# A change to a kernel

A Trainium2 kernel in raw Bass. Each change is traced through the code before it is run; then its result is given, and at the end why.

## The inputs

From the reference program:

~~~python
D_MODEL = 1024
BATCH = 1
SEQ = 256
DEPTH = 2
D_MIX = D_MODEL
D_GROUP = D_MIX // 4
HEAD_DIM = 64
RET_HEADS = D_GROUP // HEAD_DIM
ML_HEADS = D_GROUP // HEAD_DIM
CHUNK = 128
S5_CH = 16
S5_GROUPS = D_GROUP // S5_CH
S5_STATE = 64
HY_ORDER = 2
HY_EMB = 33
HY_BANDS = (HY_EMB - 1) // 2
HY_FFN = 64
HY_FAST_DECAY = 0.3
HY_SLOW_DECAY = 1.5
HY_TARGET = 1e-2
SHORT_CONV = 3
D_FF = 2816
N_EXPERTS = 8
TOP_K = 2
D_FF_EXPERT = 3584
ROPE_BASE = 10000.0
EPS = 1e-5
DN_ALPHA = (2 * DEPTH) ** 0.25
DN_BETA = (8 * DEPTH) ** -0.25
N_DENSE = (DEPTH + 1) // 2
N_MOE = DEPTH // 2
RET_COLS = 4 * D_GROUP
S5_COLS = D_GROUP
HY_COLS = (HY_ORDER + 1) * D_GROUP
ML_COLS = 4 * D_GROUP + 4 * ML_HEADS
D_IN = RET_COLS + S5_COLS + HY_COLS + ML_COLS
kernel_name = "hybrid_parallel_heads_encoder"
~~~

The reference program's inputs, by name, type and shape:

~~~text
x: float32 [1, 256, 1024]
ln_in_w: float32 [1024]
ln_in_b: float32 [1024]
w_in: float32 [2, 1024, 3088]
w_out: float32 [2, 1024, 1024]
ret_gn_w: float32 [2, 256]
s5_a_re: float32 [2, 2, 16, 64]
s5_a_im: float32 [2, 2, 16, 64]
s5_log_dt: float32 [2, 2, 16]
s5_b_re: float32 [2, 16, 64, 16]
s5_b_im: float32 [2, 16, 64, 16]
s5_c_re: float32 [2, 2, 16, 16, 64]
s5_c_im: float32 [2, 2, 16, 16, 64]
s5_d: float32 [2, 256]
s5_w_glu: float32 [2, 256, 256]
hy_conv_w: float32 [2, 3, 768]
hy_conv_b: float32 [2, 768]
hy_w1: float32 [2, 33, 64]
hy_b1: float32 [2, 64]
hy_w2: float32 [2, 64, 64]
hy_b2: float32 [2, 64]
hy_w3: float32 [2, 64, 1024]
hy_freq: float32 [2, 64]
hy_bias: float32 [2, 2, 256]
ml_conv_w: float32 [2, 3, 512]
ml_conv_b: float32 [2, 512]
ml_gate_b: float32 [2, 4, 4]
ml_gn_w: float32 [2, 256]
ln1_w: float32 [2, 1024]
ln1_b: float32 [2, 1024]
ln2_w: float32 [2, 1024]
ln2_b: float32 [2, 1024]
ffn_w1: float32 [1, 1024, 2816]
ffn_w3: float32 [1, 1024, 2816]
ffn_w2: float32 [1, 2816, 1024]
moe_router: float32 [1, 1024, 8]
moe_w1: float32 [1, 8, 1024, 3584]
moe_w3: float32 [1, 8, 1024, 3584]
moe_w2: float32 [1, 8, 3584, 1024]
~~~

## The kernel

This version passes the check below. Parts that the changes do not touch are left out, as marked.

~~~python
import math
from contextlib import ExitStack
import numpy as np
import concourse.bass as bass
from concourse import mybir
F32 = mybir.dt.float32
F32R = mybir.dt.float32r
I32 = mybir.dt.int32
ALU = mybir.AluOpType
ACT = mybir.ActivationFunctionType
AX = mybir.AxisListType
P = 128
D = 1024
L = 256
TT = L // P
KT = D // P
DEPTH = 2
# ... lines 18 to 25 left out
EPS = 1e-5
ALPHA = (2 * DEPTH) ** 0.25
# ... lines 28 to 30 left out
SLOTS = 4
# ... lines 32 to 34 left out
HS = KT // 2
UPW = 2 * KT * FC
# ... lines 37 to 39 left out
MOE_SLOTS = (2, 3, 0, 1)
# ... lines 41 to 45 left out
WIN_LOADS = ((0, (0, 3)), (1, (8, 9)), (2, (10, 11)), (1, (1, 2)), (2, (6, 7)), (0, (4, 5)))
WOUT_LOADS = ((1, 2), (2, 7))
OUT_ORDER = (3, 2, 0, 1)
TILES = ((0, 1), (1, 0), (0, 1), (1, 0), (0, 1))
# ... lines 50 to 70 left out
def trunk(nc, x, ln, const, par, w_in, w_out, ffn, moe, tab, out):
    ctx = ExitStack()
    with ctx:
        place_of = {}
        def sb(name, shape, dt=F32):
            tensor = ctx.enter_context(nc.sbuf_tensor(name, shape, dt))
            place_of[name] = nc.sbuf_base - 4 * math.prod(shape[1:])
            assert name in ("lead", "over") or place_of[name] % (4 * LINE) == 128
            return tensor
        def sem(name):
            return ctx.enter_context(nc.semaphore(name))
# ... lines 82 to 85 left out
        ring = [sb(f"ring{i}", [P, SLOT]) for i in range(SLOTS)]
        h = sb("h", [P, TT, D])
        lnb = sb("lnb", [P, 2 * D])
        cst = sb("cst", [P, CONST_W])
        pr = sb("pr", [P, PAR_W])
        hT = sb("hT", [P, KT, L])
        ret = sb("ret", [P, 2048])
        vo = sb("vo", [P, -(-TT * VO // LINE) * LINE])
        uT = sb("uT", [P, 2, L])
        cv = sb("cv", [P, 10, L])
# ... lines 96 to 108 stand in the diff
        ex_w2_hi = [over_sb(f"ex_w2_hi{i}", a, 0, [P, 2 * D]) for i, a in enumerate(("spec", "hT"))]
        ex_mid = [over_sb("ex_mid_hi", "cv", 2048, [P, 2, L]), over_sb("ex_mid_lo", "uT", 0, [P, 2, L])]
        assert UPW <= CONST["rot_c"][0] and 2 * KT * P <= PAR["gate_w"][0]
        ex_up_hi = over_sb("ex_up_hi", "cst", 0, [P, KT, 2 * FC])
        assert all(place_of[f"ring{i}"] == place_of["ring0"] + 4 * i * SLOT for i in range(SLOTS))
        win = [nc.alloc_sbuf_tensor_at(f"win{i}", [P, MIX], F32, offset=place_of["ring0"] + 4 * i * MIX)
               for i in range(3)]
        ring_lo = [over_sb(f"ring_lo{i}", f"ring{i}", 0, [P, SLOT]) for i in range(SLOTS)]
        ex_x = [[over_sb(f"ex_x{i}_{n}", a, q * KT * P, [P, KT, P]) for q, n in enumerate(("hi", "lo"))]
# ... lines 118 to 124 left out
        place = [over_sb(f"place{i}", "sc", 1536 + i * 256, [P, L]) for i in range(2)]
        bank = [ctx.enter_context(nc.psum_tensor(f"bank{i}", [P, 512], F32)) for i in range(8)]
# ... lines 127 to 166 left out
        def s5_table(i):
            src = ring[3][:, i * 1024:(i + 1) * 1024] if i < 6 else ring[2][:, (i - 2) * 1024:(i - 1) * 1024]
# ... lines 169 to 188 left out
        def sm(a, n):
            return small[:, a:a + n]
        mv = sm(0, 4).rearrange("p (t s) -> p t s", t=2)
        bst = sm(4, 24).rearrange("p (t c s) -> p t c s", t=2, c=2)
        var, rstd = sm(28, 2), sm(30, 2)
        hmean, hvar, hrstd = sm(32, 8), sm(40, 8), sm(48, 8)
        gts = sm(56, 32).rearrange("p (t g) -> p t g", t=2)
        colsb = sm(88, 32)
        emm, den, rden = sm(120, 16), sm(136, 16), sm(152, 16)
# ... lines 198 to 203 stand in the diff
        cmp1 = vo[:, 192:320].rearrange("p (t a b) -> p t a b", t=2, a=8)
        cmp2 = vo[:, 320:448].rearrange("p (t a b) -> p t a b", t=2, a=8)
        rt1 = vo[:, 448:456]
        sil = [sc[:, i * 256:(i + 1) * 256] for i in range(2)]
        mid = sc[:, 512:768]
        alpha_id = sc[:, 768:768 + P]
        acc = ret[:, :].rearrange("p (t d) -> p t d", t=2)
        o = spec[:, :, :, :].rearrange("p s t n -> p s (t n)")
        LAST = ((0, 0), (1, 0), (0, 1), (1, 1))
        LAST_BANK = (6, 7, 4, 5)
        s_id, s_cst, s_par, s_ln = sem("identity_in"), sem("const_in"), sem("params_in"), sem("ln_in")
        s_x = [sem(f"x_in{t}") for t in range(TT)]
# ... lines 216 to 219 left out
        up_in = [sem(f"ex_up_loaded{i}") for i in range(SLOTS)]
        w2_in = [sem(f"ex_w2_loaded{i}") for i in range(SLOTS)]
# ... lines 222 to 227 stand in the diff
            sem("filt_mm"), sem("filt_reduced"), sem("filt_sin"), sem("filt_raw"), sem("filt_windowed"),
            sem("filt_squared"), sem("filt_norm_sum"), sem("filt_norm_sqrt"), sem("filt_plus_minus"),
# ... lines 230 to 234 left out
        pj, u_ev, cv_c, cv_ev, rot_ev, vg_ev, vo_ev, gate_ev, silqk = (
            sem("proj_psum"), sem("u_evac"), sem("conv_centre"), sem("conv_done"), sem("rotary_done"),
            sem("ret_vg_ready"), sem("ml_vo_ready"), sem("gates_ready"), sem("ml_qk_ready"))
        z_tr, z_tm, z_sp, z_pr, z_iv, z_out = (
            sem("hy_z_transposed"), sem("hy_z_tm"), sem("hy_spec_psum"), sem("hy_product"),
            sem("hy_inverse"), sem("hy_z_ready"))
        r_tr, r_qk, r_s, r_st, r_o = (
# ... lines 242 to 253 left out
        d_x, d_uh, d_ul, d_up, d_sil, d_pr, d_mh, d_mid, d_wh, d_dn = (
# ... lines 255 to 257 left out
        q_res = sem("residual_scaled")
# ... lines 259 to 264 left out
        e_p, e_g, e_xg, e_tm, e_t, e_sil, e_mid, e_dn, e_y, e_sc, e_acc = (
# ... lines 266 to 298 left out
        def _(sp):
# ... lines 300 to 304 left out
            def load_win(l, j):
                b, _ = win_use(l, j)
                if j >= 3:
                    before = WIN_LOADS[{3: 1, 4: 2, 5: 0}[j]] if j < 6 else WIN_LOADS[j - 3]
                    sp.wait_ge(pj, 12 * l + POS[before[1][1]] + 1)
                src = w_in[l, j] if j < 6 else w_out[l, j - 6]
                sp.dma_start(win[b][:, :], src).then_inc(win_in[b], 16)
            def load_up(c, chunk):
                s = MOE_SLOTS[c % SLOTS]
                sp.dma_start(ring[s][:, 0:UPW], chunk[:, 0:UPW]).then_inc(up_in[s], 16)
# ... lines 315 to 320 left out
            def load_ln(n):
# ... lines 322 to 326 left out
                elif n:
                    sp.wait_ge(h_ready, 2 * n)
                sp.dma_start(ln_home(n), ln[n]).then_inc(s_ln, 16)
            for t in range(TT):
                sp.dma_start(h[:, t, :], x[t * P:(t + 1) * P, :]).then_inc(s_x[t], 16)
# ... lines 332 to 346 left out
            sp.wait_ge(n_tr, 2)
            load_ln(1)
# ... lines 349 to 355 stand in the diff
            sp.wait_ge(freed, 9)
            load_win(1, 0)
# ... lines 358 to 377 left out
            sp.wait_ge(mix_ready, 8)
# ... lines 379 to 407 left out
            for c in range(2):
                sp.wait_ge(o_ready, 2 + c)
                part = slice(c * 512, (c + 1) * 512)
                sp.dma_start(out[P:2 * P, part], o[:, 1, part]).then_inc(s_out, 16)
            sp.wait_ge(s_out, 16 * 3)
        @block.gpsimd
        def _(po):
            nc.gpsimd.memset(mhalf, -0.5).then_inc(init, 1)
            po.wait_ge(init, 1)
            for n in range(NLN):
# ... lines 418 to 432 left out
                for i, t in enumerate(TILES[n]):
                    po.wait_ge(ln_var, 2 * n + i + 1)
                    nc.gpsimd.tensor_tensor(rstd[:, t:t + 1], var[:, t:t + 1], mhalf[:, 0:1], ALU.pow
                                            ).then_inc(ln_rstd, 1)
        @block.tensor
        def _(pe):
            mm, tr = nc.tensor.matmul, nc.tensor.transpose
            def keep_busy(count, b):
                for _ in range(count):
                    mm(bank[b][:, 384:512], ident, ident, start=True, stop=True)
            def logits(i):
                t = TILES[3][i]
                rw = W("router").rearrange("p (k n) -> p k n", k=KT)
                for k in range(KT):
                    if k % HS == 0:
                        pe.wait_ge(ht_ready, 12 + 2 * i + k // HS + 1)
# ... lines 449 to 454 stand in the diff
                        keep_busy(6, 4)
                    elif n == 3 and i:
# ... lines 457 to 459 left out
                    pe.wait_ge(h_ready, 2 * n + i + 1)
                    for j in range(2):
                        for q in range(4):
                            k = 4 * j + q
                            ins = tr(bank[HT_BANK[n] + 2 * t + j][:, q * P:(q + 1) * P], h[:, t, k * P:(k + 1) * P],
                                     ident)
# ... lines 466 to 474 stand in the diff
                    pe.wait_ge(s_par, 16 * (l + 1))
                    pe.wait_ge(s_pos, 16)
                    mm(pb[0][0:64, 0:L], w1_feat, z_feat, start=True, stop=True).then_inc(f_mm, 1)
                elif k == 1:
                    pe.wait_ge(f_sin, 2 * l + 1)
                    mm(pb[1][0:64, 0:L], W("hy_w12", 64), fx[3], start=True, stop=True).then_inc(f_mm, 1)
# ... lines 481 to 509 left out
            def unit(l, i):
# ... lines 511 to 519 left out
                j, part = next((j, w[1].index(i)) for j, w in enumerate(WIN_LOADS) if i in w[1])
# ... lines 521 to 541 left out
                ins.then_inc(pj, 1)
            def hyena_transposes(l, n):
# ... lines 544 to 546 left out
                else:
                    pe.wait_ge(z_out, 2 * l + 1)
                for t in range(TT):
                    for c in range(2):
                        src = cv[:, c, t * P:(t + 1) * P]
# ... lines 552 to 587 left out
            def ret_scores(l, a):
# ... lines 589 to 592 left out
                if a >= 2:
                    pe.wait_ge(r_st, 4 * l + a - 1)
# ... lines 595 to 598 left out
            def ret_out(l, a):
                pe.wait_ge(r_st, 4 * l + a + 1)
# ... lines 601 to 625 left out
            def ml_scores(l, a):
                o = HD * (a % 2)
                if a == 0:
                    pe.wait_ge(silqk, 2 * l + 2)
                    pe.wait_ge(z_out, 2 * l + 2)
# ... lines 631 to 642 left out
            def ml_out(l, a):
                if a == 0:
# ... lines 645 to 647 left out
                    pe.wait_ge(r_st, 4 * l + 4)
# ... lines 649 to 671 left out
            def s5_y(l, i):
# ... lines 673 to 677 left out
                for n in range(4):
                    d, part = n // 2, n % 2
# ... lines 680 to 691 left out
            done = {}
            def out_product(l, group, b):
# ... lines 694 to 699 left out
                t, hf = b // 2, b % 2
# ... lines 701 to 715 left out
                if n == 3:
                    assert b == OUT_ORDER[sum(done[key] == 4 for key in done if key[0] == l) - 1]
                    ins.then_inc(mix_ready, 1)
# ... lines 719 to 892 left out
            def dense():
                NU = 2 * NC_FF
                def up(u):
                    for w in range(2):
# ... lines 897 to 905 stand in the diff
                    pe.wait_ge(d_mid, 2 * u + 2)
                    w2 = ff_w2 if u < NU - 1 else ff_w2_end
                    for t in range(TT):
                        for hf in range(2):
                            for n, (i, j) in enumerate(SPLIT):
                                ins = mm(bank[2 * t + hf][:, :], ff_mid[i][:, u % 2, t * P:(t + 1) * P],
                                         w2[j][:, hf * 512:(hf + 1) * 512], start=False,
# ... lines 913 to 915 left out
                    ins.then_inc(d_dn, 1)
                for u in range(NU):
# ... lines 918 to 923 stand in the diff
                for k in range(7, 11):
                    pre(1, k)
# ... lines 926 to 942 left out
            mm(bank[5][:, NE:2 * NE], K("before"), sel[:, 1, :], start=False, stop=True).then_inc(q_pos, 1)
            mm(bank[3][:, 0:NE], K("ones"), sel[:, 0, :], start=True, stop=False)
            mm(bank[3][:, 0:NE], K("ones"), sel[:, 1, :], start=False, stop=True).then_inc(q_pos, 1)
# ... lines 946 to 958 left out
            def placing(x):
                pe.wait_ge(e_xg, 4 * (x // 2) + 3)
                if x % 2:
                    pe.wait_ge(e_acc, 4 * (x - 1))
# ... lines 963 to 966 left out
            def scatter(x, q0):
# ... lines 968 to 971 left out
                for q in (q0, q0 + 1):
                    if q >= 2:
                        pe.wait_ge(e_acc, x * 4 + (q - 1))
# ... lines 975 to 978 left out
            def scatter_last(x):
                pe.wait_ge(e_t, x + 1)
                pe.wait_ge(e_acc, 4 * x)
                for (t, hf), b in zip(LAST, LAST_BANK):
                    pe.wait_ge(e_yl, x * 2 + hf + 1)
# ... lines 984 to 987 left out
            def up(g, carried):
                x, c = g // NC_E, g % NC_E
                b = bank[4 + g % 2]
                lo = ring_lo[MOE_SLOTS[g % SLOTS]][:, 0:UPW].rearrange("p (k n) -> p k n", k=KT)
# ... lines 992 to 1009 left out
            def down(g):
# ... lines 1011 to 1017 left out
                lo = ring_lo[MOE_SLOTS[g % SLOTS]]
# ... lines 1019 to 1034 left out
            def all_experts(b):
# ... lines 1036 to 1039 left out
                for i in range(CH):
# ... lines 1041 to 1052 left out
                    elif x < x0 + NE - 1:
                        if c == 7:
                            pe.wait_ge(e_acc, 4 * x)
# ... lines 1056 to 1063 left out
            crowded = pe.value_load(over[0:1, 0:1], min_val=0, max_val=1)
            with pe.If(crowded == 1):
                all_experts(1)
# ... lines 1067 to 1082 stand in the diff
                            bank[HT_BANK[n] + 2 * t + j][:, :].rearrange("p (q n) -> p q n", q=4), ACT.Copy
                            ).then_inc(ht_ready, 1)
# ... lines 1085 to 1090 left out
            def pre(l, k):
# ... lines 1092 to 1095 left out
                elif k in (3, 5):
                    t = (k - 3) // 2
                    ac.wait_ge(f_win, 4 * l + 2 * t + 2)
                    act(fsq[t], filt[:, t], ACT.Square).then_inc(f_sq, 1)
# ... lines 1100 to 1102 left out
                elif k == 11:
                    act(s5v[5], s5v[3], ACT.Abs).then_inc(ach, 1)
                    act(s5v[6], s5v[3], ACT.Sin, scale=TURN).then_inc(c_exp, 1)
                    ac.wait_ge(ach, l + 1)
                    ac.wait_ge(s_pos, 16)
                    act(s5v[7], s5v[5], ACT.Sin, scale=-TURN, bias=K("halfpi")).then_inc(c_exp, 1)
                elif 13 <= k < 21:
# ... lines 1110 to 1119 left out
                    act(b[:, 1], tfr, ACT.Sin, scale=TURN).then_inc(t_tab, 1)
                    act(b[:, 0], tfr, ACT.Abs).then_inc(t_tab, 1)
                    ac.wait_ge(t_tab, 3 * v + 2)
                    act(b[:, 0], b[:, 0], ACT.Sin, scale=-TURN, bias=K("halfpi")).then_inc(t_tab, 1)
# ... lines 1124 to 1126 left out
            def take_unit(l, i):
                b = bank[UNIT_BANK[POS[i]]]
                ac.wait_ge(pj, 12 * l + POS[i] + 1)
                if i == 0:
                    act(uT[:, :, :], b[:, :].rearrange("p (t n) -> p t n", t=2), ACT.Copy).then_inc(u_ev, 1)
                elif i < 6:
                    for q in range(2):
                        t = 2 * (i - 1) + q
                        act(cv[:, t, :], b[:, q * L:(q + 1) * L], ACT.Identity,
                            scale=conv_w[:, t, 1:2], bias=conv_w[:, t, 3:4]).then_inc(cv_c, 1)
# ... lines 1137 to 1148 left out
            def hyena(l, n):
                u = 2 * l + n
                ac.wait_ge(z_tr, u + 1)
                act(sc[:, 0:512], bank[0][:, :], ACT.Copy).then_inc(z_tm, 1)
# ... lines 1153 to 1158 left out
            def ret_qk(l):
                for half in range(2):
                    ac.wait_ge(r_tr, 2 * l + half + 1)
                    act(qkT[:, 2 * half:2 * half + 2, :], bank[4 + half][:, :].rearrange("p (q n) -> p q n", q=2),
                        ACT.Copy).then_inc(r_qk, 1)
            def ml_gates(l, j):
                ac.wait_ge(m_gt, 2 * l + j + 1)
                ac.wait_ge(b_y, 8 * l + 2)
                act(g4[:, 2 * j:2 * j + 2, :], bank[4][0:H, :].rearrange("p (k n) -> p k n", k=2),
                    ACT.Copy).then_inc(m_g4, 1)
            def ml_log(l):
                ac.wait_ge(m_abs, l + 1)
                act(ex, ex, ACT.Exp, scale=-1.0).then_inc(m_exp, 1)
                ac.wait_ge(m_exp, l + 1)
                act(ex, ex, ACT.Ln, bias=1.0).then_inc(m_ln, 1)
# ... lines 1174 to 1176 left out
            def ml_exps(l, a):
# ... lines 1178 to 1181 left out
                for d in range(2):
                    m, n = (0, 1) if d == 0 else (1, 0)
                    col = (d * 2 + m) * H + a
                    act(w[:, 3 * d + 2], c[:, d * L + n * P:d * L + (n + 1) * P], ACT.Exp, scale=-1.0,
                        bias=colsb[:, col:col + 1]).then_inc(m_w, 1)
                    for t in range(TT):
                        col = (d * 2 + t) * H + a
                        act(w[:, 3 * d + t], wmask[:, a % 2, d, t, :], ACT.Exp,
                            bias=colsb[:, col:col + 1]).then_inc(m_w, 1)
# ... lines 1191 to 1196 left out
            def mix_0():
# ... lines 1198 to 1234 left out
                s5_gate(0)
                ml_exps(0, 0)
# ... lines 1237 to 1242 stand in the diff
                take_unit(1, 8)
                take_unit(1, 9)
# ... lines 1245 to 1262 left out
                head_out(2, 4, W("ret_gn"), 0)
                ml_exps(1, 0)
# ... lines 1265 to 1270 stand in the diff
                act(ex_up_hi[:, HS * q:HS * (q + 1), :], wt[:, HS * q:HS * (q + 1), :], ACT.Copy).then_inc(e_uh, 1)
            def ff_up_hi(u, w):
                s, v = ff_use(u // 2)
# ... lines 1274 to 1280 stand in the diff
            evacuate_h(0)
            for l in range(DEPTH):
                if l == 0:
# ... lines 1284 to 1294 stand in the diff
                        if u < 2 * NC_FF - 1:
                            ac.wait_ge(d_up, 2 * u + 1)
                            ff_up_hi(u + 1, 0)
# ... lines 1298 to 1303 left out
                        ac.wait_ge(d_up, 2 * u + 2)
# ... lines 1305 to 1308 left out
                        act(ff_mid[0][:, u % 2, :], mid, ACT.Copy).then_inc(d_mh, 1)
# ... lines 1310 to 1315 left out
                                ac.wait_ge(t_st[q], 16 * 4)
                            ff_w2_hi(u + 1, ff_w2_end)
# ... lines 1318 to 1325 stand in the diff
                ac.wait_ge(e_g, 4 * m + (q + 1))
                for i in range(2):
                    ins = act(ex_x[(2 * m + i) % 3][0][:, 2 * q:2 * q + 2, :],
                              bank[6 + q % 2][:, :].rearrange("p (k e s) -> p k e s", k=2, e=2)[:, :, i, :], ACT.Copy)
                ins.then_inc(e_xh, 1)
            def take_y(x):
                for q in range(2):
# ... lines 1333 to 1336 left out
                    act(y_hi[:, q * 512:(q + 1) * 512], bank[2 * (x % 2) + q][:, :], ACT.Copy).then_inc(e_y, 1)
            def mid_hi(g):
                ac.wait_ge(e_mt, g + 1)
                act(ex_mid[0][:, g % 2, :], bank[4 + g % 2][:, 0:L], ACT.Copy).then_inc(e_mh, 1)
            def all_experts(b):
                x0 = b * NE
                if b:
                    ac.wait_ge(o_ready, 3)
                    ac.wait_ge(up_in[MOE_SLOTS[CH % SLOTS]], 16 * (CH // SLOTS + 1))
# ... lines 1346 to 1350 left out
                for i in range(CH):
# ... lines 1352 to 1359 left out
                    if more:
                        ac.wait_ge(up_in[after], 16 * ((g + 1) // SLOTS + 1))
                        ac.wait_ge(e_uu, 2 * g + 1)
                        split_up(0, after)
                    if not more:
                        ac.wait_ge(w2_in[here], 16 * (g // SLOTS + 1))
                        ac.wait_ge(e_dn, g + 1)
                        for f, done_ in enumerate((e_lh, e_wh)):
                            act(ex_w2_hi[g % 2][:, f * D:(f + 1) * D], ring[here][:, UPW + f * D:UPW + (f + 1) * D],
                                ACT.Copy).then_inc(done_, 1)
# ... lines 1370 to 1373 left out
                    split_up(1, after)
                    ac.wait_ge(w2_in[here], 16 * (g // SLOTS + 1))
                    ac.wait_ge(e_dn, g + 1)
                    act(ex_w2_hi[g % 2][:, :], ring[here][:, UPW:SLOT], ACT.Copy).then_inc(e_wh, 1)
                    if c == 1 and x > x0:
# ... lines 1379 to 1384 stand in the diff
            with ac.If(crowded == 1):
                all_experts(1)
                ac.wait_ge(ln_var, 2 * NLN + 2)
                act(rstd, var, ACT.Sqrt).then_inc(o_sd, 1)
        @block.vector
        def _(ve):
            tt, ts, stt = nc.vector.tensor_tensor, nc.vector.tensor_scalar, nc.vector.scalar_tensor_tensor
            count = [0]
            def link(ins):
                count[0] += 1
                ins.then_inc(dch, 1)
# ... lines 1396 to 1403 stand in the diff
                    ts(var[:, t:t + 1], mv[:, t, 1:2], EPS, None, ALU.add).then_inc(ln_var, 1)
                for i, t in enumerate(TILES[n]):
                    if n or i == 0:
                        stats(i, t)
                    if n == 0 and i == 0:
                        stats(1, TILES[0][1])
                    if i == 0:
                        ve.wait_ge(s_ln, 16 * (n + 1))
                    for c in range(2):
                        part = slice(c * 512, (c + 1) * 512)
                        ins = stt(out=h[:, t, part], in0=src(t, c), scalar=mv[:, t, 0:1], in1=ln_home(n)[:, part],
                                  op0=ALU.subtract, op1=ALU.mult)
                    link(ins)
# ... lines 1417 to 1431 stand in the diff
                    ve.wait_ge(d_dn, 2 * NC_FF)
            def pre_norm(l):
                ve.wait_ge(f_sqrt, l + 1)
                link(nc.vector.reciprocal(rnorm_[l], rnorm_[l]))
            def s5_angle(l):
# ... lines 1437 to 1443 left out
                tt(tf, th, tf, ALU.subtract).then_inc(c_th, 1)
            def pre(l, k):
                fx, filt, pm, rnorm, pb = fx_[l], filt_[l], pm_[l], rnorm_[l], pre_bank[l]
                if k in (0, 1):
# ... lines 1448 to 1455 left out
                    ts(fx[2], fx[2], 3.1415925, -3.1415925, ALU.min, ALU.max).then_inc(f_red, 1)
# ... lines 1457 to 1504 left out
                elif k < 21:
# ... lines 1506 to 1523 left out
                    tt(tfr, ph, kk, ALU.subtract).then_inc(t_ph, 1)
# ... lines 1525 to 1537 left out
            def rotary(l, i):
                t = i - 6
                b = bank[UNIT_BANK[POS[i]]]
                ve.wait_ge(pj, 12 * l + POS[i] + 1)
# ... lines 1542 to 1552 left out
            def gates(l):
                ve.wait_ge(pj, 12 * l + POS[9] + 1)
# ... lines 1555 to 1573 left out
            def hyena_gate(l, n):
# ... lines 1575 to 1579 left out
                dst = cv[:, 0:2, :] if n == 0 else yT[:, 4:6, :]
                tt(dst, cv[:, 0:2, :], cv[:, 2 + 2 * n:4 + 2 * n, :], ALU.mult).then_inc(z_out, 1)
            def head_norm(m, o):
# ... lines 1583 to 1588 left out
                ts(hvar, hvar, 1.0 / HD, EPS, ALU.mult, ALU.add).then_inc(n_var, 1)
# ... lines 1590 to 1595 left out
            def ret_decay(l, a):
# ... lines 1597 to 1602 left out
                ins.then_inc(r_st, 1)
# ... lines 1604 to 1607 left out
            def ml_rows_a(l):
# ... lines 1609 to 1611 left out
                stt(out=ex, in0=f, scalar=-1.0, in1=f, op0=ALU.mult, op1=ALU.max).then_inc(m_abs, 1)
            def ml_rows_b(l):
# ... lines 1614 to 1623 left out
                stt(out=nmrow, in0=acum, scalar=-1.0, in1=crow, op0=ALU.mult, op1=ALU.subtract).then_inc(m_rows, 1)
# ... lines 1625 to 1680 left out
            def s5_tile_scan(l, i):
# ... lines 1682 to 1701 left out
                stt(out=x2[:, 0], in0=T[:, 1], scalar=-1.0, in1=p2[:, 1], op0=ALU.mult, op1=ALU.mult).then_inc(b_x, 1)
# ... lines 1703 to 1838 left out
            def up_lo(g, q, s):
                ve.wait_ge(e_uh, g * 2 + (q + 1))
                half = slice(q * UPW // 2, (q + 1) * UPW // 2)
                hi = ex_up_hi[:, HS * q:HS * (q + 1), :].rearrange("p k n -> p (k n)")
                tt(ring_lo[s][:, half], ring[s][:, half], hi.bitcast(F32), ALU.subtract).then_inc(e_ul, 1)
# ... lines 1844 to 1873 stand in the diff
                        if u == 1:
                            s5_angle(1)
                        ve.wait_ge(d_sil, u + 1)
                        tt(mid, sil[u % 2], bank[4 + u % 2][:, L:2 * L], ALU.mult).then_inc(d_pr, 1)
                        if u < 2 * NC_FF - 1:
                            ff_up_lo(u + 1, 1)
                        ve.wait_ge(d_mh, u + 1)
                        tt(ff_mid[1][:, u % 2, :], mid, ff_mid[0][:, u % 2, :].bitcast(F32), ALU.subtract
# ... lines 1882 to 1893 left out
                    layer_norm(2, lambda t, c: bank[2 * t + c][:, :], dense_done)
                    for k in range(7, 11):
                        pre(1, k)
            lg, sel, el = rt[0], rt[1], rt[2]
            def keep_h_lo(i, t):
# ... lines 1899 to 1905 stand in the diff
            other, own = bc(lg, 2, NE), bc(lg, 3, NE)
            tt(cmp1, other, own, ALU.is_gt)
# ... lines 1908 to 1911 left out
            ts(sel, rt[3], 1.5, None, ALU.is_lt).then_inc(q_sel, 1)
            ve.wait_ge(q_sel, 1)
            ts(rt[4], sel, -4096.0, 4096.0, ALU.mult, ALU.add)
            link(nc.vector.tensor_reduce(rt1[:, 0:2], lg, AX.X, ALU.max))
            tt(el, lg, bc(rt1[:, 0:2], 2, NE), ALU.subtract).then_inc(q_l, 1)
# ... lines 1917 to 1920 left out
            def gates_and_total():
# ... lines 1922 to 1928 left out
                ts(over[:, 0:1], rt1[:, 6:7], P + 0.5, None, ALU.is_gt).then_inc(q_px, 1)
# ... lines 1930 to 1937 left out
            def add(x, q0):
                for q in (q0, q0 + 1):
                    ve.wait_ge(e_sc, x * 4 + (q + 1))
                    part = acc[:, q // 2, (q % 2) * 512:(q % 2 + 1) * 512]
                    stt(out=part, in0=bank[6 + q % 2][:, :], scalar=comb[:, q // 2, x % NE:x % NE + 1], in1=part,
                        op0=ALU.mult, op1=ALU.add).then_inc(e_acc, 1)
# ... lines 1944 to 1951 left out
            def take_y_lo(x):
                for q in range(2):
                    ve.wait_ge(e_y, x * 2 + (q + 1))
                    tt(y_lo[:, q * 512:(q + 1) * 512], bank[2 * (x % 2) + q][:, :],
                       y_hi[:, q * 512:(q + 1) * 512].bitcast(F32), ALU.subtract).then_inc(e_yl, 1)
            def mid_lo(g):
                ve.wait_ge(e_mh, g + 1)
                tt(ex_mid[1][:, g % 2, :], bank[4 + g % 2][:, 0:L], ex_mid[0][:, g % 2, :].bitcast(F32),
                   ALU.subtract).then_inc(e_mid, 1)
            def w2_lo(g):
                s = MOE_SLOTS[g % SLOTS]
                ve.wait_ge(e_wh, g + 1)
                tt(ring_lo[s][:, UPW:SLOT], ring[s][:, UPW:SLOT], ex_w2_hi[g % 2][:, :].bitcast(F32),
                   ALU.subtract).then_inc(e_wl, 1)
            def w2_lo_half(g, f):
# ... lines 1967 to 1971 left out
                part = slice(UPW + f * D, UPW + (f + 1) * D)
                tt(ring_lo[s][:, part], ring[s][:, part], ex_w2_hi[g % 2][:, f * D:(f + 1) * D].bitcast(F32),
                   ALU.subtract).then_inc((e_ll, e_wl)[f], 1)
            def add_last(x, n):
                t, hf = LAST[n]
# ... lines 1977 to 1997 stand in the diff
                take_y_lo(x)
# ... lines 1999 to 2018 stand in the diff
            def all_experts(b):
                x0 = b * NE
                if b:
                    for q in range(2):
                        up_lo(CH, q, MOE_SLOTS[CH % SLOTS])
                prepare(x0 // 2)
                if not b:
# ... lines 2026 to 2033 stand in the diff
                    after = MOE_SLOTS[(g + 1) % SLOTS]
                    more = i < CH - 1
# ... lines 2036 to 2070 left out
            with ve.If(crowded[0] == 1):
                ts(posx, posx, float(P), None, ALU.subtract).then_inc(q_px, 1)
# ... lines 2073 to 2166 left out
        .transpose(1, 0, 2).reshape(P, MIX) for w in WIN_LOADS]) for l in range(DEPTH)])
# ... lines 2168 to 2185 left out
~~~

## The check

Each version is built for the chip and then run in the instruction-level simulator with its race detector on. The run must end, and the outputs must be finite and agree with the reference within bounds. A version can fail by a data race, a semaphore race, a deadlock, NaN or inf, wrong values, a read of memory that it has not written, or a refusal by the build. The simulator fills memory that was never written with NaN and refuses most reads of bytes that still belong to an earlier tile.

## Change 1, to the kernel above

~~~diff
--- before.py
+++ after.py
@@ -96,13 +96,14 @@
         yT = sb("yT", [P, KT, L])
         spec = sb("spec", [P, 2, TT, 512])
         sc = sb("sc", [P, 2048])
-        small = sb("small", [P, 360])
+        small = sb("small", [P, 368])
         over = sb("over", [P, 8], I32)
         def over_sb(name, under, first, shape):
             return nc.alloc_sbuf_tensor_at(name, shape, F32R, offset=place_of[under] + 4 * first)
         xs = f"ring{SPLIT_SLOT}"
         ff_x = [over_sb("ff_x_hi", "hT", 0, [P, KT, L]), over_sb("ff_x_lo", xs, 0, [P, KT, L])]
         ff_up = [over_sb(f"ff_up_{n}", xs, (1 + i) * KT * L, [P, 2, KT, P]) for i, n in enumerate(("hi", "lo"))]
+        ff_up_first = [over_sb(f"ff_up_first_{n}", "ring0", i * KT * L, [P, 2, KT, P]) for i, n in enumerate(("hi", "lo"))]
         ff_w2 = [over_sb(f"ff_w2_{n}", "lnb", i * D, [P, D]) for i, n in enumerate(("hi", "lo"))]
         ff_w2_end = [over_sb(f"ff_w2_end_{n}", "yT", i * D, [P, D]) for i, n in enumerate(("hi", "lo"))]
         ff_mid = [over_sb(f"ff_mid_{n}", "sc", 1024 + i * 512, [P, 2, L]) for i, n in enumerate(("hi", "lo"))]
@@ -198,6 +199,8 @@
         s5v = [sm(168 + 16 * i, 16) for i in range(11)]
         mexp = sm(344, 1)
         mhalf = sm(345, 8)
+        sums = sm(353, 4).rearrange("p (t c) -> p t c", t=2)
+        nmean, squares = sm(357, 2), sm(359, 2)
         rt = [vo[:, 16 * i:16 * i + 16].rearrange("p (t e) -> p t e", t=2) for i in range(8)]
         posx = vo[:, 128:160].rearrange("p (t e) -> p t e", t=2)
         comb = vo[:, 160:192].rearrange("p (t e) -> p t e", t=2)
@@ -222,6 +225,7 @@
         dch, ach, pch = sem("dve_chain"), sem("act_chain"), sem("pool_chain")
         ln_var, ln_rstd, h_ready, ht_ps, ht_ready = (
             sem("ln_var"), sem("ln_rstd"), sem("h_ready"), sem("ht_transposed"), sem("ht_ready"))
+        ln_mean, ln_sq = sem("ln_minus_mean"), sem("ln_squares_summed")
         mix_ready = sem("residual_psum")
         init = sem("init_done")
         f_mm, f_red, f_sin, f_raw, f_win, f_sq, f_sum, f_sqrt, f_pm, f_spm, f_spec = (
@@ -349,7 +353,7 @@
             sp.wait_ge(n_ev, 2)
             sp.wait_ge(z_out, 2)
             sp.dma_start(pr[:, :], par[1]).then_inc(s_par, 16)
-            sp.wait_ge(mix_ready, 4)
+            sp.wait_ge(d_up, 2)
             load_ff(2)
             for i in range(3, NC_FF):
                 load_ff(i)
@@ -449,6 +453,8 @@
                     ins = mm(bank[6][:, t * NE:(t + 1) * NE], hT[:, k, t * P:(t + 1) * P], rw[:, k, :],
                              start=(k == 0), stop=(k == KT - 1))
                 ins.then_inc(q_lg, 1)
+            def scaled_h(t, hf):
+                mm(bank[2 * t + hf][:, :], alpha_id, h[:, t, hf * 512:(hf + 1) * 512], start=True, stop=False)
             def transposes_of_h(n):
                 for i, t in enumerate(TILES[n]):
                     if n == 1 and i:
@@ -466,9 +472,8 @@
                         ins.then_inc(ht_ps, 1)
                     if n == 1:
                         pe.wait_ge(d_id, 1)
-                        for hf in range(2):
-                            mm(bank[2 * t + hf][:, :], alpha_id, h[:, t, hf * 512:(hf + 1) * 512],
-                               start=True, stop=False)
+                        for hf in range(2 - i):
+                            scaled_h(t, hf)
             def pre(l, k):
                 fx, fsq, pm, pb = fx_[l], fsq_[l], pm_[l], pre_bank[l]
                 if k == 0:
@@ -897,9 +902,9 @@
                         pe.wait_ge(d_ul, 2 * u + w + 1)
                         for k in range(KT):
                             if u == w == 0 and k % HS == 0:
-                                pe.wait_ge(d_x, 2 + 2 * (k // HS))
+                                pe.wait_ge(d_x, 3 + k // HS)
                             for n, (i, j) in enumerate(SPLIT):
-                                ins = mm(bank[4 + u % 2][:, w * L:(w + 1) * L], ff_up[j][:, w, k, :],
+                                ins = mm(bank[4 + u % 2][:, w * L:(w + 1) * L], (ff_up if u else ff_up_first)[j][:, w, k, :],
                                          ff_x[i][:, k, :], start=(k == 0 and n == 0), stop=(k == KT - 1 and n == 2))
                         ins.then_inc(d_up, 1)
                 def down(u):
@@ -918,6 +923,8 @@
                     up(u)
                     if u:
                         down(u - 1)
+                    else:
+                        scaled_h(TILES[1][1], 1)
                     if u in PRE1:
                         pre(1, PRE1[u])
                 down(NU - 1)
@@ -1067,16 +1074,17 @@
         @block.scalar
         def _(ac):
             act = nc.scalar.activation
-            def keep_h(t):
+            def keep_h_hi(t):
                 act(h_hi[t][:, :], h[:, t, :], ACT.Copy).then_inc(q_hi, 1)
-                act(acc[:, t, :], h[:, t, :], ACT.Copy, scale=ALPHA).then_inc(q_res, 1)
+            def sum_squares(src, t, done, to):
+                ac.wait_ge(ln_mean, done)
+                act(to, src[:, t, :], ACT.Square, bias=nmean[:, t:t + 1],
+                    accum_out=squares[:, t:t + 1]).then_inc(ln_sq, 1)
             def evacuate_h(n):
                 dst = ff_x[0] if n == 1 else hT
                 for i, t in enumerate(TILES[n]):
                     if n == 3 and i:
-                        ac.wait_ge(up_in[MOE_SLOTS[0]], 16)
-                        split_up(0, MOE_SLOTS[0])
-                        keep_h(TILES[3][0])
+                        keep_h_hi(TILES[3][0])
                     for j in range(2):
                         ac.wait_ge(ht_ps, 4 * n + 2 * i + j + 1)
                         act(dst[:, 4 * j:4 * j + 4, t * P:(t + 1) * P],
@@ -1237,6 +1245,9 @@
                 ml_exps(0, 1)
                 ml_exps(0, 2)
                 ml_exps(0, 3)
+                ac.wait_ge(pj, 12)
+                for w in range(2):
+                    ff_up_hi(0, w)
                 head_out(1, 4, W("ml_gn"), 6)
             def mix_1():
                 take_unit(1, 0)
@@ -1265,6 +1276,11 @@
                 ml_exps(1, 1)
                 ml_exps(1, 2)
                 ml_exps(1, 3)
+                ac.wait_ge(z_out, 4)
+                ac.wait_ge(r_st, 8)
+                ac.wait_ge(up_in[MOE_SLOTS[0]], 16)
+                for q in range(2):
+                    split_up(q, MOE_SLOTS[0])
                 head_out(3, 4, W("ml_gn"), 6)
             def split_up(q, s):
                 wt = ring[s][:, 0:UPW].rearrange("p (k n) -> p k n", k=KT)
@@ -1274,7 +1290,8 @@
                 if w == 0 and u % 2 == 0:
                     ac.wait_ge(loaded[s], v)
                 wt = ring[s][:, 0:2 * KT * FC].rearrange("p (k w n) -> p k w n", k=KT, w=2)
-                act(ff_up[0][:, w], wt[:, :, w, (u % 2) * P:(u % 2 + 1) * P], ACT.Copy).then_inc(d_uh, 1)
+                act((ff_up if u else ff_up_first)[0][:, w], wt[:, :, w, (u % 2) * P:(u % 2 + 1) * P], ACT.Copy
+                    ).then_inc(d_uh, 1)
             def ff_w2_hi(u, dst):
                 w2 = ring[ff_use(u // 2)[0]][:, 2 * KT * FC + (u % 2) * D:][:, 0:D]
                 act(dst[0][:, :], w2, ACT.Copy).then_inc(d_wh, 1)
@@ -1284,11 +1301,11 @@
                     mix_0()
                 else:
                     mix_1()
+                a, b = TILES[2 * l + 1]
+                sum_squares(h, a, 2 * l + 1, sc[:, 1024:2048])
                 if l == 0:
-                    ac.wait_ge(mix_ready, 4)
                     act(alpha_id, ident, ACT.Copy, scale=ALPHA).then_inc(d_id, 1)
-                    for w in range(2):
-                        ff_up_hi(0, w)
+                sum_squares(h, b, 2 * l + 2, sc[:, 1024:2048])
                 evacuate_h(2 * l + 1)
                 if l == 0:
                     for u in range(2 * NC_FF):
@@ -1318,8 +1335,9 @@
                         if u == 1:
                             s5_radius(1)
                     evacuate_h(2)
-            keep_h(TILES[3][1])
-            split_up(1, MOE_SLOTS[0])
+            keep_h_hi(TILES[3][1])
+            for t in TILES[3]:
+                act(acc[:, t, :], h[:, t, :], ACT.Copy, scale=ALPHA).then_inc(q_res, 1)
             ac.wait_ge(q_l, 1)
             act(rt[2], rt[2], ACT.Exp).then_inc(q_ex, 1)
             def take_x(m, q):
@@ -1379,6 +1397,8 @@
                         take_y(x - 1)
                 mid_hi(b * CH + CH - 1)
                 take_y(x0 + NE - 1)
+                for t in range(TT):
+                    sum_squares(acc, t, 2 * DEPTH + 2 * b + t + 1, hT[:, t * HS:(t + 1) * HS, :])
             all_experts(0)
             ac.wait_ge(q_px, 2)
             crowded = ac.value_load(over[0:1, 0:1], min_val=0, max_val=1)
@@ -1396,8 +1416,8 @@
                 ve.wait_ge(dch, count[0])
             def layer_norm(n, src, ready):
                 def stats(i, t):
-                    for c in (OUT_ORDER[2 * i] % 2, OUT_ORDER[2 * i + 1] % 2) if n % 2 else range(2):
-                        ready(i, t, c)
+                    ready(i)
+                    for c in range(2):
                         ins = nc.vector.bn_stats(bst[:, t, c, :], src(t, c))
                     link(ins)
                     link(nc.vector.bn_aggr(mv[:, t, :], bst[:, t].rearrange("p c s -> p (c s)")))
@@ -1417,15 +1437,45 @@
                     ve.wait_ge(ln_rstd, 2 * n + i + 1)
                     stt(out=h[:, t, :], in0=h[:, t, :], scalar=rstd[:, t:t + 1], in1=ln_home(n)[:, D:2 * D],
                         op0=ALU.mult, op1=ALU.add).then_inc(h_ready, 1)
+            def minus_mean(t):
+                ts(nmean[:, t:t + 1], sums[:, t, 0:1], sums[:, t, 1:2], -1.0 / D, ALU.add, ALU.mult).then_inc(ln_mean, 1)
+            def variance(t, done):
+                ve.wait_ge(ln_sq, done)
+                ts(var[:, t:t + 1], squares[:, t:t + 1], 1.0 / D, EPS, ALU.mult, ALU.add).then_inc(ln_var, 1)
+            def mixed_norm(l):
+                n = 2 * l + 1
+                a, b = TILES[n]
+                cen_ = ret.rearrange("p (t d) -> p t d", t=TT)
+                def residual(q):
+                    ve.wait_ge(mix_ready, 4 * l + q + 1)
+                    t, c = OUT_ORDER[q] // 2, OUT_ORDER[q] % 2
+                    part = h[:, t, c * 512:(c + 1) * 512]
+                    link(stt(out=part, in0=part, scalar=ALPHA, in1=bank[2 * t + c][:, :], op0=ALU.mult, op1=ALU.add,
+                             accum_out=sums[:, t, c:c + 1]))
+                def centre(i, t):
+                    ve.wait_ge(ln_mean, 2 * l + i + 1)
+                    link(stt(out=cen_[:, t, :], in0=h[:, t, :], scalar=nmean[:, t:t + 1], in1=lnb[:, 0:D],
+                             op0=ALU.add, op1=ALU.mult))
+                def scale(i, t):
+                    ve.wait_ge(ln_rstd, 2 * n + i + 1)
+                    stt(out=h[:, t, :], in0=cen_[:, t, :], scalar=rstd[:, t:t + 1], in1=lnb[:, D:2 * D],
+                        op0=ALU.mult, op1=ALU.add).then_inc(h_ready, 1)
+                residual(0)
+                residual(1)
+                minus_mean(a)
+                ve.wait_ge(s_ln, 16 * (n + 1))
+                centre(0, a)
+                residual(2)
+                variance(a, 2 * l + 1)
+                residual(3)
+                minus_mean(b)
+                scale(0, a)
+                variance(b, 2 * l + 2)
+                centre(1, b)
+                scale(1, b)
             def of(tensor):
                 return lambda t, c: tensor[:, t, c * 512:(c + 1) * 512]
-            def mixed(l):
-                def ready(i, t, c):
-                    ve.wait_ge(mix_ready, 4 * l + OUT_ORDER.index(2 * t + c) + 1)
-                    part = h[:, t, c * 512:(c + 1) * 512]
-                    link(stt(out=part, in0=part, scalar=ALPHA, in1=bank[2 * t + c][:, :], op0=ALU.mult, op1=ALU.add))
-                return ready
-            def dense_done(i, t, c):
+            def dense_done(i):
                 if i == 0:
                     ve.wait_ge(d_half, 1)
                 else:
@@ -1844,30 +1894,34 @@
             def ff_up_lo(u, w):
                 ve.wait_ge(d_uh, 2 * u + w + 1)
                 wt = ring[ff_use(u // 2)[0]][:, 0:2 * KT * FC].rearrange("p (k w n) -> p k w n", k=KT, w=2)
-                tt(ff_up[1][:, w], wt[:, :, w, (u % 2) * P:(u % 2 + 1) * P], ff_up[0][:, w].bitcast(F32),
+                dst = ff_up if u else ff_up_first
+                tt(dst[1][:, w], wt[:, :, w, (u % 2) * P:(u % 2 + 1) * P], dst[0][:, w].bitcast(F32),
                    ALU.subtract).then_inc(d_ul, 1)
             def ff_w2_lo(u, dst):
                 ve.wait_ge(d_wh, u + 1)
                 w2 = ring[ff_use(u // 2)[0]][:, 2 * KT * FC + (u % 2) * D:][:, 0:D]
                 tt(dst[1][:, :], w2, dst[0][:, :].bitcast(F32), ALU.subtract).then_inc(d_mid, 1)
-            layer_norm(0, of(h), lambda i, t, c: ve.wait_ge(s_x[t], 16))
+            layer_norm(0, of(h), lambda i: ve.wait_ge(s_x[TILES[0][i]], 16))
             for l in range(DEPTH):
                 ve.wait_ge(ht_ready, 8 * l + 4)
                 if l == 0:
                     mix_0()
                 else:
                     mix_1()
-                layer_norm(2 * l + 1, of(h), mixed(l))
+                for w in range(2):
+                    if l == 0:
+                        ff_up_lo(0, w)
+                    else:
+                        up_lo(0, w, MOE_SLOTS[0])
+                mixed_norm(l)
                 if l == 0:
-                    ff_up_lo(0, 0)
-                    for j in range(2):
-                        for i, t in enumerate(TILES[1]):
+                    for i, t in enumerate(TILES[1]):
+                        for j in range(2):
                             ve.wait_ge(ht_ready, 4 + 2 * i + j + 1)
                             k, c = 4 * j, t * P
                             tt(ff_x[1][:, k:k + 4, c:c + P],
                                bank[HT_BANK[1] + 2 * t + j][:, :].rearrange("p (q n) -> p q n", q=4),
                                ff_x[0][:, k:k + 4, c:c + P].bitcast(F32), ALU.subtract).then_inc(d_x, 1)
-                    ff_up_lo(0, 1)
                     for u in range(2 * NC_FF):
                         if u < 2 * NC_FF - 1:
                             ff_up_lo(u + 1, 0)
@@ -1899,7 +1953,6 @@
                 ve.wait_ge(q_res, i + 1)
                 ve.wait_ge(q_hi, i + 1)
                 tt(h_lo[:, t, :], h[:, t, :], h_hi[t][:, :].bitcast(F32), ALU.subtract).then_inc(q_lo, 1)
-            up_lo(0, 0, MOE_SLOTS[0])
             keep_h_lo(0, TILES[3][0])
             ve.wait_ge(q_lg, 2)
             link(nc.vector.tensor_copy(lg, bank[6][:, 0:16].rearrange("p (t e) -> p t e", t=2)))
@@ -1977,21 +2030,13 @@
                 ve.wait_ge(e_sc, x * 4 + n + 1)
                 part = acc[:, t, hf * 512:(hf + 1) * 512]
                 stt(out=part, in0=bank[LAST_BANK[n]][:, :], scalar=comb[:, t, x % NE:x % NE + 1], in1=part,
-                    op0=ALU.mult, op1=ALU.add).then_inc(e_acc, 1)
+                    op0=ALU.mult, op1=ALU.add, accum_out=sums[:, t, hf:hf + 1]).then_inc(e_acc, 1)
             def last_norm(b):
                 x = b * NE + NE - 1
-                def stats(t):
-                    for c in range(2):
-                        ins = nc.vector.bn_stats(bst[:, t, c, :], acc[:, t, c * 512:(c + 1) * 512])
-                    link(ins)
-                    link(nc.vector.bn_aggr(mv[:, t, :], bst[:, t].rearrange("p c s -> p (c s)")))
-                    ts(var[:, t:t + 1], mv[:, t, 1:2], EPS, None, ALU.add).then_inc(ln_var, 1)
                 def centre(t):
-                    for c in range(2):
-                        part = slice(c * 512, (c + 1) * 512)
-                        ins = stt(out=o[:, t, part], in0=acc[:, t, part], scalar=mv[:, t, 0:1], in1=lnb[:, part],
-                                  op0=ALU.subtract, op1=ALU.mult)
-                    link(ins)
+                    ve.wait_ge(ln_mean, 2 * DEPTH + 2 * b + t + 1)
+                    link(stt(out=o[:, t, :], in0=acc[:, t, :], scalar=nmean[:, t:t + 1], in1=lnb[:, 0:D],
+                             op0=ALU.add, op1=ALU.mult))
                 def scale(t, a, z):
                     stt(out=o[:, t, a:z], in0=o[:, t, a:z], scalar=rstd[:, t:t + 1], in1=lnb[:, D + a:D + z],
                         op0=ALU.mult, op1=ALU.add).then_inc(o_ready, 1)
@@ -1999,20 +2044,24 @@
                 for n in range(3):
                     add_last(x, n)
                 ve.wait_ge(e_acc, 4 * x + 3)
-                stats(0)
+                minus_mean(0)
                 add_last(x, 3)
                 ve.wait_ge(e_acc, 4 * x + 4)
-                stats(1)
+                minus_mean(1)
                 ve.wait_ge(s_ln, 16 * (NLN + b))
                 centre(0)
+                variance(0, 2 * DEPTH + 2 * b + 1)
                 if b:
+                    variance(1, 2 * DEPTH + 2 * b + 2)
                     ve.wait_ge(o_sd, 1)
                     link(nc.vector.reciprocal(rstd, rstd))
+                    scale(0, 0, D)
+                    centre(1)
                 else:
+                    centre(1)
                     ve.wait_ge(ln_rstd, 2 * NLN - 1)
-                scale(0, 0, D)
-                centre(1)
-                if not b:
+                    scale(0, 0, D)
+                    variance(1, 2 * DEPTH + 2)
                     ve.wait_ge(ln_rstd, 2 * NLN)
                 scale(1, 0, 512)
                 scale(1, 512, D)
@@ -2026,8 +2075,6 @@
                     gates_and_total()
                 for q in range(4):
                     x_lo(x0 // 2, q)
-                    if q == 1 and not b:
-                        up_lo(0, 1, MOE_SLOTS[0])
                 for i in range(CH):
                     g = b * CH + i
                     x, c = g // NC_E, g % NC_E
~~~

### Trace

1. The hunks, in order.
- `small` grows 360 to 368. `ff_up_first` hi/lo are laid over `ring0`, 2048 floats each.
- Views `sums` (353..356), `nmean` (357..358), `squares` (359..360).
- New semaphores `ln_mean`, `ln_sq`.
- SP: the wait before `load_ff(2)` becomes `d_up` 2 instead of `mix_ready` 4.
- PE: `scaled_h`; bank 1's product moves behind `up(0)`; the `d_x` waits become 3 and 4; `up(0)` reads `ff_up_first`.
- ACT: `keep_h` is split; `sum_squares` is added; `ff_up_hi(0, w)` and the first `split_up` move into the mixes, before the last `head_out`; the `acc` copies come after both evacuations; a final `sum_squares` writes into `hT`.
- DVE: `layer_norm` loses its per-half ready; `mixed_norm` is new and uses `ret` as `cen_`; `ff_up_lo(0, w)` and `up_lo(0, w)` move ahead of it; the `d_x` loop order is swapped; `last_norm` takes sums from `accum_out`; the old `up_lo` calls go.

2. Space and names. `mhalf = sm(345, 8)` ends at 353 and `squares` ends at 361, below 368, so nothing overlaps. Growth is 32 bytes. Only `over` follows `small`, and the alignment assert exempts it.

3. Does `ff_up_first` overwrite live weights? It covers floats 0..4095 of ring0. The win buffers start at ring0 in steps of MIX, whose value is left out. The loads into buffer 0 hold two units each, each unit KT=8 by 256 columns, which gives 4096, so the region is `win0`. Its last layer-0 load is j=5, units 4 and 5; `WOUT_LOADS` names buffers 1 and 2. ACT waits `pj` 12, all twelve units, before writing. The lo half is written by DVE after `d_uh`, hence after the same point. Closed by `ac.wait_ge(pj, 12)`.

4. Can `load_ff(2)` land too early? `d_up` 2 is the end of `up(0)`, w=1, the last reader of `ff_up_first`. PE completes matmuls in order, and this one follows `mix_ready` 4, so the w_out readers are done too. Does it deadlock? `up(0)` needs chunk 0 and ln 1. The load of ln 1 is printed earlier on SP; the issue of chunk 0 is in left-out lines, and the change touches no line before that wait. No cycle is visible.

5. `d_x`. DVE now goes i=0 (t=1): j=0, 1 give counts 1, 2; i=1 (t=0): j=0, 1 give 3, 4. PE needs k 0..3 of both t, which is count 3, and k 4..7, which is count 4. `3 + k // HS` gives exactly 3 and 4. `up(0)` writes bank 4. If `HT_BANK[1]` is 4 (left out), the third DVE read is bank 4 itself, so it is finished at 3; bank 5 is first written by `up(1)`, after 4.

6. `scaled_h`. For i=0 (t=1) banks 3 and 2 get both halves; for i=1 (t=0) only bank 0 does; bank 1 comes after `up(0)`. `down(0)` is called at u=1, so bank 1's `start=True` still precedes its accumulation. All four were read by `residual`, and `residual(3)` precedes `scale(0, a)`, the first `h_ready` of this norm. No bank is cleared under a reader.

7. `mixed_norm` by numbers, l=0, a=1, b=0. `OUT_ORDER` 3, 2 gives t=1, c=1 then c=0, so `minus_mean(1)` has both sums, each ordered by `link`. It raises `ln_mean` to 1; ACT squares tile 1 and raises `ln_sq` to 1; `variance(a, 1)` raises `ln_var` to 3, and Pool waits 2·1+0+1 = 3 for t=1. Tile 0 gives `ln_mean` 2, `ln_sq` 2, `ln_var` 4. l=1 uses 3, 4 and `ln_var` 7, 8. `scale(0, a)` overwrites `h` only after `variance(a)` has waited for ACT's read; `scale(1, b)` likewise. Square(h − mean) summed, over D, plus EPS is the variance; `nmean` already carries the minus sign, matching `op0=ALU.add`.

8. A cycle between ACT and DVE? ACT waits `ln_mean` 1, writes `alpha_id`, then waits `ln_mean` 2. DVE reaches `minus_mean(b)` needing only `ln_sq` 1 and `mix_ready` 4. ACT's evacuation follows, and its transposes need `scale(0, a)`, which needs `ln_rstd` 3. There is no loop.

9. Scratch. `sc[:, 1024:2048]` is written after `ln_mean` 1, which follows `mix_ready` 2 and all of DVE's mix; PE then has only output products left, reading `yT` and w_out. Any Pool use of `sc` is in left-out lines. `ff_mid` lo is later written by DVE after `ln_sq` 2. `cen_` overlays `ret`; `acc` is the same memory, and ACT writes it only after the second tile's evacuation, which follows `scale(1, b)`. Closed.

10. `lnb` in place of `ln_home(n)`: do they agree for n=1 and 3? The body of `ln_home` is left out. The last norm reads `lnb` directly; `layer_norm` keeps `ln_home` for n=0 and 2. Not decidable from print.

11. `split_up` for expert chunk 0 now runs before `head_out(3)`. It overwrites `cst` 0..4095. The waits `z_out` 4 and `r_st` 8 cover hyena and retention, and ACT is past `ml_exps(1, 3)`. Which constants lie below `rot_c` is left out. The wait `up_in[2]` would deadlock if SP's load sat behind `mix_ready` 8. Slot 2 is clear of the 12288 floats of win buffers if a slot holds 6144, which fits a load before that wait; the lines are left out. The counts `e_uh` 1, 2 meet `up_lo(0, q)`.

12. `keep_h_lo(0)` waits `q_res` 1, raised for `TILES[3][0]` first. The order agrees, and ACT's path to it needs no later DVE work.

13. The end. `LAST` completes t=0 after three adds and t=1 after four; the `e_acc` waits match. `ln_mean` is 5, 6 (b=1: 7, 8), `ln_sq` the same, `ln_var` 9, 10 against Pool's n=4. With b=1, `ln_var` 11, 12 meets `2 * NLN + 2` before `o_sd`. `hT` was `ex_w2_hi[1]`; its PE and DVE readers finished before the last add.

14. Operands. `stt` takes one PSUM input. `ts` mixes a pointer scalar with an immediate. The final Square reads [P,1024] and writes [P,4,256]: equal counts, unequal rank. Whether the builder demands equal shapes, and whether `stt` takes `accum_out`, the Trainium skill does not say. `ret.rearrange` is called on the tensor itself, where other lines slice first.

15. Weighing. No printed line gives a fault. The riskiest new access is `ff_up_first` over `win0`, closed by `ac.wait_ge(pj, 12)`. The remaining doubts are the builder's view of the rank mismatch, the early overwrite of `cst` and the unseen SP order. The forecast is a pass, with a refusal by the build as the next likeliest.

Verdict before the run: it passes the check (chance of passing: 75 in 100).

### Result

The version passed the check.

## Why change 1 passed

A near version failed with a data race:

~~~text
RaceCondition: Single-core race (core 0)
WRITE(sc) without proper synchronization with prior op READ(place1_86) which is PE instruction #6768, but this WRITE is only synchronized with PE instructions through #6766.
Prior Instruction I-8942 :  PE Matmult out=[dt.float32@bank5_set:[[512, 128], [1, 512]]] in=[dt.float32r@y_lo_80_set+512:[[1024, 128], [1, 512]], dt.float32r@place1_86_set+128:[[256, 128], [1, 128]]] start_tensor_calc=False stop_tensor_calc=True tile_size=(128, 128) tile_position=(0, 0)  update:S[ex_scatter_psum]++1
[cut]
~~~

From that version to this one:

~~~diff
--- before.py
+++ after.py
@@ -1077,7 +1077,7 @@
             def keep_h_hi(t):
                 act(h_hi[t][:, :], h[:, t, :], ACT.Copy).then_inc(q_hi, 1)
-            def sum_squares(src, t, done):
+            def sum_squares(src, t, done, to):
                 ac.wait_ge(ln_mean, done)
-                act(sc[:, 1024:2048], src[:, t, :], ACT.Square, bias=nmean[:, t:t + 1],
+                act(to, src[:, t, :], ACT.Square, bias=nmean[:, t:t + 1],
                     accum_out=squares[:, t:t + 1]).then_inc(ln_sq, 1)
             def evacuate_h(n):
@@ -1303,8 +1303,8 @@
                     mix_1()
                 a, b = TILES[2 * l + 1]
-                sum_squares(h, a, 2 * l + 1)
+                sum_squares(h, a, 2 * l + 1, sc[:, 1024:2048])
                 if l == 0:
                     act(alpha_id, ident, ACT.Copy, scale=ALPHA).then_inc(d_id, 1)
-                sum_squares(h, b, 2 * l + 2)
+                sum_squares(h, b, 2 * l + 2, sc[:, 1024:2048])
                 evacuate_h(2 * l + 1)
                 if l == 0:
@@ -1399,5 +1399,5 @@
                 take_y(x0 + NE - 1)
                 for t in range(TT):
-                    sum_squares(acc, t, 2 * DEPTH + 2 * b + t + 1)
+                    sum_squares(acc, t, 2 * DEPTH + 2 * b + t + 1, hT[:, t * HS:(t + 1) * HS, :])
             all_experts(0)
             ac.wait_ge(q_px, 2)
~~~

The place that could most easily break is the final sum of squares, which for t=0 can run before the last expert's scatter is finished. DVE calls `minus_mean(0)` after `ve.wait_ge(e_acc, 4 * x + 3)`, so three of the four products in `LAST` have ended. ACT's `sum_squares` for t=0 waits only for that mean. The fourth product, `LAST[3]` = (1, 1) in bank 5, may still be running on PE.

In the near version that call wrote `sc[:, 1024:2048]`. `place[1]` is laid over `sc` from 1536 + 256 = 1792 to 2047, inside that range. The message names this pair: a WRITE of `sc` against a bank5 matmul reading `place1_86_set+128`, the t=1 half, with `y_lo` at +512, the second half of the columns. The write was ordered only through PE instruction #6766, and the read is #6768. The rule comes from the message.

The passing version sends the squares to `hT[:, t * HS:(t + 1) * HS, :]`. Those bytes held `ex_w2_hi[1]`. Its use by PE's down products likely precedes the scatter on PE's queue, and the skill page on PSUM says matmuls complete in program order; the body of `down` is left out. The two mixed norms still write `sc`, and the simulator accepted them.

On a chip. No chip run of this version is shown, and a pass in the simulator leaves that open.

The trace in hindsight. The forecast was right, though step 13 decided the critical place in one clause: "its PE and DVE readers finished before the last add". It never set the unfinished fourth product against `place[1]` in `sc`, the reason for using `hT`.

Step 8 is false in "needing only `ln_sq` 1 and `mix_ready` 4": before `minus_mean(b)` DVE also waits for `s_ln` at 16 * (n + 1), 32 for l=0, and for `ln_mean` 1 in `centre(0, a)`.

The pass settles for the simulator the doubts of step 10 (`lnb` for `ln_home`), step 11 (constants under `cst`, SP's load order) and step 14 (unequal rank, `accum_out`, `ret.rearrange`). Steps 3, 4, 5, 9, 10 and 11 rested partly on left-out lines.

To carry over. When a reduction over one tile starts before the last product of another tile ends, check that its throwaway output does not lie over an operand which that product still reads.
